# A change to a kernel

A Trainium2 kernel in raw Bass. Each change is traced through the code before it is run; then its result is given, and at the end why.

## The inputs

From the reference program:

~~~python
D_MODEL = 1024
BATCH = 1
SEQ = 1024
DEPTH = 1
GRID_W = 64
CTX_LEN = 256
MIX_W = D_MODEL
GDN_W = MIX_W // 2
GDN_DK = 128
GDN_DV = 128
GDN_HEADS = GDN_W // GDN_DV
SSM_W = MIX_W - GDN_W
SSM_HEADDIM = 64
SSM_HEADS = SSM_W // SSM_HEADDIM
SSM_GROUPS = 2
SSM_STATE = 128
SHORT_CONV = 3
CHUNK = 64
D_FF = ((8 * D_MODEL // 3 + 127) // 128) * 128
FFN_CONV = 3
EPS = 1e-6
GDN_SPLITS = (GDN_HEADS * GDN_DK, GDN_HEADS * GDN_DK, GDN_HEADS * GDN_DV, GDN_W, 2 * GDN_HEADS, 2 * GDN_HEADS)
SSM_SPLITS = (SSM_W, SSM_W, SSM_GROUPS * SSM_STATE, SSM_GROUPS * SSM_STATE, 2 * SSM_HEADS)
IN_DIM = sum(GDN_SPLITS) + sum(SSM_SPLITS)
GDN_CONV_CH = 2 * GDN_HEADS * GDN_DK + GDN_HEADS * GDN_DV
SSM_CONV_CH = SSM_W + 2 * SSM_GROUPS * SSM_STATE
D_RNN = 1024
RNN_BLOCKS = 8
RNN_BLOCK_W = D_RNN // RNN_BLOCKS
CONV_W = 4
LRU_C = 8.0
N_HEADS = 8
QK_NOPE = 128
QK_ROPE = 64
QK_DIM = QK_NOPE + QK_ROPE
V_DIM = 128
Q_LORA = 256
KV_LORA = 256
ROPE_THETA = 10000.0
Q_BLOCK = 128
def setup_inputs(seed=0):
    out = dict(first_inputs(seed))
    for name, value in second_inputs(seed + 1).items():
        if name != "x":
            out[name + "_2"] = value
    return out
def setup_inputs(seed=0):
    import zlib
    import numpy as np
    out = dict(_drawn_inputs(seed))
    spreads = {}
    factors = {'ctx': 3.374,
     'c_ctx': 3.836,
     'gdn_norm_g': 2.763,
     'ssm_conv_b': 3.003,
     'ssm_norm_g': 2.704,
     'ffn_conv_b': 3.46,
     'lru_ba_2': 64.0,
     'lru_bx_2': 38.251,
     'q_norm_g_2': 4.246,
     'kv_norm_g_2': 2.754,
     'qk_norm_q_g_2': 4.05,
     'qk_norm_k_g_2': 4.253,
     'router_bg_2': 18.594,
     'router_be_2': 15.554,
     'conv_b_2': 4.267}
    for name, (base, spread) in spreads.items():
        noise = np.random.default_rng([zlib.crc32(name.encode()), seed]).standard_normal(out[name].shape)
        drawn = base * np.exp(spread * noise) if base else spread * noise
        out[name] = jnp.asarray(drawn.astype(out[name].dtype))
    for name, factor in factors.items():
        out[name] = (out[name] * factor).astype(out[name].dtype)
    return out
~~~

## The kernel

This version passes the check below. Parts that the changes do not touch are left out, as marked.

~~~python
import numpy as np
from contextlib import ExitStack, contextmanager
import concourse.bass as bass
from concourse import mybir
from concourse.alu_op_type import AluOpType as ALU
F32 = mybir.dt.float32
I32 = mybir.dt.int32
U32 = mybir.dt.uint32
ACT = mybir.ActivationFunctionType
AX = mybir.AxisListType
P = 128
BANK = 512
# ... lines 13 to 15 left out
NX, NC = SEQ // P, CTX // P
NT = NX + NC
T = SEQ + CTX
EPS = 1e-6
GH, SH, SG = 4, 8, 2
SP = 64
GW = GH * P
# ... lines 23 to 28 left out
NH, NOPE, ROPE, DV = 8, 128, 64, 128
QK = NOPE + ROPE
LORA = 256
LT = LORA // P
NG, EPG = 8, 8
NE = NG * EPG
# ... lines 35 to 73 left out
def stage(nc, *names):
    number = next(STAGE_NUMBERS)
    sems = [nc.alloc_semaphore(f"{n}_s{number}") for n in names]
# ... lines 77 to 79 left out
def chunks_of(total, first=0):
    out = [(0, first)] if first else []
    at = first
# ... lines 83 to 97 left out
def front(nc, S, io, x_stage, h, high, low, pj):
    GROUP, N_W, N_U, FIRST = BANK, 3, 3, 4
    with ExitStack() as ctx, stage(
# ... lines 101 to 117 left out
        with nc.Block() as block:
            @block.sync
            def _(sp):
                for t in range(NT):
                    src = io["ctx"][t * P:(t + 1) * P, :] if t < NC else io["x"][(t - NC) * P:(t - NC + 1) * P, :]
# ... lines 123 to 256 left out
        self.conv, self.feat, self.tok, self.unit, self.z, self.context = conv, feat, tok, unit, z, context
        self.chunks = WHOLE if context else WHOLE[1:]
        self.first = 0 if context else NC
# ... lines 260 to 275 left out
def projections(nc, S, io, tri, high, low, pj):
    tiles = projection_tiles()
    MODS, M0 = 4 * KT, 2 * KT
    N, RING = len(tiles), 4
# ... lines 280 to 282 left out
    turned = [m for m, t in enumerate(tiles) if t.turns]
    stored = [m for m, t in enumerate(tiles) if t.feat is not None]
    convs = [m for m, t in enumerate(tiles) if t.conv is not None]
    with ExitStack() as ctx, stage(
# ... lines 287 to 292 left out
        chunk_done, free = sems[4:7], sems[7:10]
        (convolved, activated, squared, summed, norms_taken, rooted, turn_done, turn_free) = sems[10:18]
# ... lines 295 to 306 left out
        sq = tile("sq", [P, T])
        tok = [tile(f"tok{b}", [P, NT, P]) for b in range(2)]
# ... lines 309 to 326 left out
        with nc.Block() as block:
            @block.sync
            def _(sp):
# ... lines 330 to 338 left out
                def store(m):
                    t, src = tiles[m], act_t[m % RING]
# ... lines 341 to 391 left out
            def _(pe):
# ... lines 393 to 413 left out
                def sums(m, part):
                    if m < 0 or not tiles[m].unit:
                        return
                    u = count(units, m)
                    pe.wait_ge(squared, u + 1)
                    middle = (tiles[m].first + NT) // 2
                    for a in range(*((tiles[m].first, middle), (middle, NT))[part]):
                        last = nc.tensor.matmul(ps_sum[:, u * NT + a:u * NT + a + 1], sq[:, a * P:(a + 1) * P], S.ones[:, 0:1],
                                                start=True, stop=True)
                    if part == 1:
                        last.then_inc(summed, 1)
# ... lines 425 to 469 left out
            def _(act):
                def taken(m, c):
                    act.wait_ge(chunk_done[c], uses_before(m, c) + 1)
                def keep_turned(m, which):
                    t = tiles[m]
                    b = count(turned, m) % 2
                    for u in which:
# ... lines 477 to 482 left out
                        if t.conv is not None and 2 * GH <= t.conv < NQKV:
                            act.wait_ge(rooted, 1)
                            for i, a in enumerate(range(a0, a1)):
                                last = nc.scalar.activation(tok[b][:, a, :], ps_t[n % 2][:, i * P:(i + 1) * P], ACT.Copy,
                                                            scale=key_norm[:, t.conv - 2 * GH, a:a + 1])
# ... lines 488 to 677 left out
        self.tok = [tile(f"tokp{j}{d}", N_TOK * P) for j in range(2)]
# ... lines 679 to 685 left out
        self.S, self.H = tile(f"S{d}", GW), tile(f"H{d}", GW)
# ... lines 687 to 691 left out
def recurrences(nc, S, acc):
    names = DIRECTION_SEMS
    with ExitStack() as ctx, stage(nc, *[f"{n}_{d}" for d in range(2) for n in names], "chain", "zeroed",
# ... lines 695 to 755 left out
        with nc.Block() as block:
# ... lines 757 to 787 left out
            def _(pe):
# ... lines 789 to 892 left out
                def from_groups(s, d):
# ... lines 894 to 896 left out
                    for g in range(SG):
                        half = slice(g * 256, (g + 1) * 256)
                        last = mm(bank[d][2][:, half], cT(s, d, g), buf[d].H[:, half], start=True, stop=True)
                    last.then_inc(sem[d].off_ready, 1)
                def to_groups(s, d):
                    if has_out(s):
                        pe.wait_ge(sem[d].yx_taken, outs(s) + 1)
                    for g in range(SG):
                        half = slice(g * 256, (g + 1) * 256)
# ... lines 906 to 969 left out
            def _(act):
# ... lines 971 to 1001 left out
                def gate_roots(n):
# ... lines 1003 to 1008 left out
                    nc.scalar.activation(ss_of(n, 4, 1), ss_of(n, 4, 1), ACT.Sqrt, bias=S.vec[:, e0:e0 + 1],
                                         scale=1.0 / GW).then_inc(g_rooted, 1)
# ... lines 1011 to 1330 left out
def mix_out(nc, S, io, acc, mix, h, w_first, ff_parts, xT, spare, stream, ps_ff):
    FIRST = SEQ // (2 * P)
    with ExitStack() as ctx, stage(nc, "in0", "in1", "w_in0", "w_in1", "w_high_done", "w_split", "x_weighted", "y_gated", "o_gated", "summed",
                                   "rooted", "inverted", "scaled", "transposed", "high_done", "low_done", "tile_done", "added",
# ... lines 1335 to 1355 left out
        sq, y_rows = sqr, [y_row, acc_sq]
        ss, st = tile("ss_mix", [P, 2, 8]), tile("st_mix", [P, FIRST])
        ps_t = [ps_ff[2 + b][:, :, :].rearrange("p a (n c) -> p (a n) c", c=P) for b in range(2)]
        ring = [ps_ff[b // 2][:, b % 2, :] for b in range(4)]
        SUMS, SPREAD = ps_t[0][:, 0, :], ps_t[1][:, 0:4, :]
# ... lines 1361 to 1366 left out
        with nc.Block() as block:
# ... lines 1368 to 1445 left out
            def _(pe):
# ... lines 1447 to 1470 left out
                def sums(c):
                    pe.wait_ge(collected, (c + 1) * (KT - 1))
                    pe.wait_ge(low_done, NX)
                    for n in range(FIRST):
                        last = mm(SUMS[:, c * FIRST + n:c * FIRST + n + 1], acc_sq[:, n * P:(n + 1) * P], S.ones[:, 0:1], start=True, stop=True)
                    last.then_inc(token_sums, 1)
# ... lines 1477 to 1510 left out
            def _(act):
# ... lines 1512 to 1518 left out
                def roots(j):
# ... lines 1520 to 1523 left out
                    nc.scalar.activation(ss[:, j % 2, 4:5], ss[:, j % 2, 4:5], ACT.Sqrt, bias=S.vec[:, e0:e0 + 1],
                                         scale=1.0 / GW).then_inc(rooted, 1)
# ... lines 1526 to 1574 left out
            def _(dve):
                link = Chain(dve, chain)
                ts, tt, stt = nc.vector.tensor_scalar, nc.vector.tensor_tensor, nc.vector.scalar_tensor_tensor
# ... lines 1578 to 1586 left out
                def inverse(j):
                    dve.wait_ge(rooted, j + 1)
                    dve.wait_ge(o_gated, j + 1)
                    nc.vector.reciprocal(ss[:, j % 2, 0:5], ss[:, j % 2, 0:5]).then_inc(inverted, 1)
# ... lines 1591 to 1611 left out
                def norm_inverse(c):
                    dve.wait_ge(n_rooted, c + 1)
                    nc.vector.reciprocal(st[:, :], st[:, :]).then_inc(n_inverted, 1)
                def norm(c):
                    dve.wait_ge(spread, c + 1)
                    for k in range(KT + 1):
                        if k < KT:
                            dve.wait_ge(x_out[k], 16 * (c + 1))
                            x = part(xT[:, k, :], c)
                            stt(x, x, S.fac[:, 2, k:k + 1], SPREAD.rearrange("p (a b) c -> p a (b c)", a=2), ALU.mult, ALU.mult).then_inc(t_done, 1)
# ... lines 1622 to 1659 left out
        self.rot, self.kr, self.factor = row("rot", 0), row("kr", 1), row("factor", 2)
        self.tok = at("tables_tok", [P, 2 * NX], first + 3 * SEQ * 4)
def feed_forward(nc, S, io, parts, h, hidden, gu, xT, u, spare, stream, ps, tables, w_head, place):
    GATED, sets = 2 * FT, 4
    PARTS = [(0, 8), (8, 7), (15, 7)]
    N = GATED + len(PARTS) * KT
# ... lines 1666 to 1676 left out
        (first, n), m = PARTS[(t - GATED) // KT], (t - GATED) % KT
        return feature_tiles(io["ffn_w_down"][first * P:(first + n) * P, :])[:, :, m * P:(m + 1) * P], n
    with ExitStack() as ctx, stage(nc, "w_in0", "w_in1", "high_taken", "w_split", "tile_done", "free0", "free1", "free2", "free3", "convolved", "activated", "zeroed", "slot_read", "hid_high", "hid_low", "x_in",
# ... lines 1680 to 1687 left out
        w_in, free = [w_in0, w_in1], [free0, free1, free2, free3]
        wait_taken = lambda eng, t: eng.wait_ge(free[t % sets], t // sets + 1)
# ... lines 1690 to 1695 left out
        st = tile("ff_stats", [P, 3, NX])
# ... lines 1697 to 1699 left out
        sums = [gu[:, 12, :], gu[:, 13, :]]
        rot, kr, factor, tok = tables.rot, tables.kr, tables.factor, tables.tok
        ang, k, z, ints = gu[:, 18, :], gu[:, 19, :], gu[:, 21, :], gu[:, 20, :].bitcast(I32)
        lat, sq = spare, place
# ... lines 1704 to 1709 left out
        SPREAD, SUMS, LAT_SUMS = ps[(N + 2) % sets], ps[(N + 3) % sets][:, 0, :], ps[(N + 3) % sets][:, 1, :]
        with nc.Block() as block:
# ... lines 1712 to 1727 left out
            def _(pool):
                def collect(m):
                    for i in range(2):
                        pool.wait_ge(squared, 2 * m + i + 1)
# ... lines 1732 to 1734 left out
                        nc.gpsimd.tensor_tensor(sums[i], a, squares[2 * (m % 2) + i], ALU.add).then_inc(collected, 1)
# ... lines 1736 to 1746 left out
                nc.gpsimd.tensor_tensor(sq[:, 1, :], sq[:, 1, :], sq[:, 2, :], ALU.add).then_inc(keys_joined, 1)
            @block.tensor
            def _(pe):
# ... lines 1750 to 1756 left out
                for t in range(N):
                    n = weights(t)[1]
                    part = (t - GATED) // KT
                    src = h if t < GATED else hidden.part(*PARTS[part])
# ... lines 1761 to 1778 left out
                def token_sums():
# ... lines 1780 to 1784 left out
                    last.then_inc(summed, 1)
# ... lines 1786 to 1851 left out
            def _(act):
# ... lines 1853 to 1863 left out
                for f in range(FT + 1):
# ... lines 1865 to 1867 left out
                    if f < FT:
# ... lines 1869 to 1872 left out
                        last.then_inc(free[2 * f % sets], 1)
# ... lines 1874 to 1876 left out
                def u_part(m):
                    act.wait_ge(u_formed, m + 1)
                    act.wait_ge(x_out[m], 16)
                    act.wait_ge(squared, 2 * m + 2)
                    nc.scalar.activation(rounded(u.high[:, m, :]), u.x[:, m, :], ACT.Copy).then_inc(u_high, 1)
                for m in range(KT):
# ... lines 1883 to 1886 left out
                    nc.scalar.activation(squares[2 * (m % 2)], xT[:, m, :], ACT.Square).then_inc(squared, 1)
                    nc.scalar.activation(squares[2 * (m % 2) + 1], xT[:, m, :], ACT.Square, scale=S.vec[:, fg + m:fg + m + 1]).then_inc(squared, 1)
                    u_part(m)
                def latent(i):
                    act.wait_ge(tile_done, N + i + 1)
                    rows, out = ROPE if i == 0 else P, lat_ps[i % 2]
                    nc.scalar.activation(halves(sq[0:rows, i, :]), out[0:rows, :, :], ACT.Square).then_inc(lat_squared, 1)
# ... lines 1894 to 1898 left out
                    nc.scalar.activation(halves(to), out[:, :, :], ACT.Copy, scale=gain).then_inc(lat_free, 1)
                latent(0)
                act.wait_ge(mean_done, 1)
                nc.scalar.activation(S.first_norm[:, :], st[:, 0, :], ACT.Sqrt).then_inc(rooted, 1)
                act.wait_ge(mean_done, 2)
                nc.scalar.activation(st[:, 1, :], st[:, 1, :], ACT.Sqrt).then_inc(rooted, 1)
                latent(1)
                act.wait_ge(reduced, 1)
                nc.scalar.activation(rot[:, :], ang, ACT.Sin).then_inc(turned, 1)
# ... lines 1908 to 1910 left out
                nc.scalar.activation(den[:, 3, :], den[:, 3, :], ACT.Sqrt).then_inc(lat_rooted, 1)
                latent(4)
            @block.vector
            def _(dve):
                link = Chain(dve, chain)
                ts, tt, stt = nc.vector.tensor_scalar, nc.vector.tensor_tensor, nc.vector.scalar_tensor_tensor
# ... lines 1917 to 1922 left out
                for f in range(FT):
# ... lines 1924 to 1939 left out
                    tt(halves(gu[:, f, :]), con[:, :, :].rearrange("p (a r) c -> p a (r c)", a=2), ps[(2 * f + 1) % sets][:, :, :],
                       ALU.mult).then_inc(free[(2 * f + 1) % sets], 1)
# ... lines 1942 to 1946 left out
                for t in range(GATED, N):
# ... lines 1948 to 1953 left out
                    stt(halves(xT[:, m, :]), ps[t % sets][:, :, :], S.mod[:, 0, 40 + m:41 + m], halves(xT[:, m, :]), ALU.mult,
                        ALU.add).then_inc(free[t % sets], 1)
                    if t >= NORM:
                        wait_taken(dve, t)
                        ts(u.x[:, m, :], xT[:, m, :], both[:, m:m + 1], None, ALU.mult).then_inc(u_formed, 1)
# ... lines 1959 to 1963 left out
                link(ts(ang, ang, S.vec[:, f0:f0 + 1], None, ALU.mult))
                link(ts(k, ang, float(1 / TWO_PI), None, ALU.mult))
                link(nc.vector.tensor_copy(ints, k))
                link(nc.vector.tensor_copy(k, ints))
                dve.wait_ge(summed, 1)
                ts(den[:, 0, :], SUMS[:, 0:NX], 1.0 / D, EPS, ALU.mult, ALU.add)
                ts(st[:, 0, :], SUMS[:, 0:NX], 1.0 / D, EPS, ALU.mult, ALU.add).then_inc(mean_done, 1)
                dve.wait_ge(rooted, 1)
                link(nc.vector.reciprocal(S.first_norm[:, :], S.first_norm[:, :]))
                link(tt(st[:, 1, :], S.first_norm[:, :], S.first_norm[:, :], ALU.mult))
                link(tt(st[:, 1, :], st[:, 1, :], SUMS[:, NX:2 * NX], ALU.mult))
                link(ts(den[:, 1, :], st[:, 1, :], 1.0 / D, EPS, ALU.mult, ALU.add))
                ts(st[:, 1, :], st[:, 1, :], 1.0 / D, EPS, ALU.mult, ALU.add).then_inc(mean_done, 1)
                dve.wait_ge(rooted, 2)
                link(nc.vector.reciprocal(st[:, 1, :], st[:, 1, :]))
                tt(st[:, 2, :], st[:, 1, :], S.first_norm[:, :], ALU.mult).then_inc(scaled, 1)
                link(tt(den[:, 0, :], den[:, 0, :], den[:, 1, :], ALU.mult))
                link(ts(den[:, 0, :], den[:, 0, :], EPS, None, ALU.mult))
                dve.wait_ge(scaled, 1)
                link(tt(den[:, 1, :], st[:, 2, :], st[:, 2, :], ALU.mult))
                for part in (PI_A, PI_B, PI_C):
                    link(stt(ang, k, -part, ang, ALU.mult, ALU.add))
                link(ts(ang, ang, S.vec[:, h0:h0 + 1], None, ALU.add))
                for _turn in range(2):
                    link(ts(k, ang, float(np.pi), -TWO_PI, ALU.is_gt, ALU.mult))
                    link(tt(ang, ang, k, ALU.add))
                    link(ts(k, ang, -float(np.pi), TWO_PI, ALU.is_lt, ALU.mult))
                    link(tt(ang, ang, k, ALU.add))
                ts(ang, ang, 3.1415925, -3.1415925, ALU.min, ALU.max).then_inc(reduced, 1)
                dve.wait_ge(spread, 1)
                nc.vector.tensor_copy(halves(factor[:, :]), SPREAD[:, :, :]).then_inc(factor_out, 1)
                dve.wait_ge(turned, 1)
                dve.wait_ge(lat_free, 1)
                tt(z, z, rot[:, :], ALU.mult).then_inc(rotated, 1)
                dve.wait_ge(folded, 1)
                dve.wait_ge(factor_out, 1)
                tt(halves(kr[:, :]), SPREAD[:, :, :], halves(factor[:, :]), ALU.mult).then_inc(kr_done, 1)
                dve.wait_ge(lat_summed, 1)
                stt(den[:, 3, :], LAT_SUMS[:, 0:NX], 1.0 / LORA, den[:, 0, :], ALU.mult, ALU.add).then_inc(lat_mean, 1)
                link(stt(den[:, 2, :], LAT_SUMS[:, NX:2 * NX], 1.0 / QK, den[:, 1, :], ALU.mult, ALU.mult))
                link(ts(tok[:, NX:2 * NX], den[:, 2, :], EPS, None, ALU.add))
                dve.wait_ge(lat_rooted, 1)
                nc.vector.reciprocal(den[:, 3, :], den[:, 3, :]).then_inc(lat_inverted, 1)
                dve.wait_ge(lat_spread, 1)
                dve.wait_ge(lat_free, LT + 1)
                for m in range(LT):
                    tt(halves(lat[:, m, :]), halves(lat[:, m, :]), SPREAD[:, :, :], ALU.mult)
                dve.wait_ge(q_summed, LT)
# ... lines 2012 to 2021 stand in the diff
    units = [(h, b) for h in range(NH) for b in BLOCK_ORDER]
# ... lines 2023 to 2043 stand in the diff
        q_n, q_r, k_n, k_r = [lambda h, i=i: qk[:, h % 2, i, :] for i in range(4)]
        half = lambda c: slice(c * BANK, (c + 1) * BANK)
        with nc.Block() as block:
            @block.sync
            def _(sp):
                for h in range(1, NH):
                    if h >= 3:
                        sp.wait_ge(unit_done, UPH * (h - 2) + 8)
                    sp.dma_start(w[h % 2][:, :, :, :], io["w_head"][h]).then_inc(w_in[h % 2], 16)
            @block.tensor
            def _(pe):
                def head_unit(h, j):
                    kind, c = HEAD_UNITS[j]
                    n = UPH * h + j
                    out, W = pj[n % 2], weights_of(h)
                    if j == 0 and h:
                        pe.wait_ge(w_in[h % 2], 16 * ((h + 1) // 2))
                    if n >= 2:
                        pe.wait_ge(free[n % 2], n // 2)
                    if kind in ("q", "q_rope", "k"):
                        i, first = {"q": (0, LT), "q_rope": (1, LT), "k": (2, 0)}[kind]
                        for m in range(LT):
                            last = nc.tensor.matmul(out[:, :], W[:, m, i, :], lat[:, first + m, half(c)], start=(m == 0), stop=(m == LT - 1))
                    elif kind == "v":
                        for t in range(4):
                            for m in range(LT):
                                at = (4 * c + t) * P
# ... lines 2071 to 2091 stand in the diff
                    if u % NX == 0:
                        pe.wait_ge(head_ready, h + 1)
                        pe.wait_ge(squared, 3 * (h + 1))
                    if u >= 2:
                        pe.wait_ge(exp_done, u - 1)
                    q_cols = slice(b * P, (b + 1) * P)
                    for at, n in chunks_of((b + 1) * P):
                        out, final = sc[u % 2][:, at:at + n], at + n == (b + 1) * P
                        nc.tensor.matmul(out, q_n(h)[:, q_cols], k_n(h)[:, at:at + n], start=True, stop=False)
                        nc.tensor.matmul(out, q_r(h)[:, q_cols], k_r(h)[:, at:at + n], start=False, stop=not final)
                    if u == 0:
                        pe.wait_ge(mask_ready, 1)
                    nc.tensor.matmul(sc[u % 2][:, q_cols], rounded(one[:, :]), rounded(mask[:, :]), start=False, stop=True).then_inc(scores_done, 1)
                def turn(u):
                    pe.wait_ge(probs_done, u + 1)
                    if u >= 1:
                        pe.wait_ge(turned_out, u)
                    for t in range(units[u][1] + 1):
                        last = nc.tensor.transpose(tr[:, t * P:(t + 1) * P], p[u % 2][:, t * P:(t + 1) * P], S.ident)
                    last.then_inc(turned, 1)
                def values(u):
                    h, b = units[u]
                    pe.wait_ge(turned_out, u + 1)
                    if u >= 1:
                        pe.wait_ge(o_copied, u)
# ... lines 2117 to 2126 stand in the diff
                    at, following = u % NX, u < U and units[u][0] + 1 < NH
                    h = units[u][0] if u < U else NH
# ... lines 2129 to 2144 stand in the diff
                        if following and at == 4:
                            pe.wait_ge(sums_taken, h + 2)
                        values(u - 1)
            @block.scalar
            def _(act):
                def head_unit(h, j):
                    kind, c = HEAD_UNITS[j]
                    n = UPH * h + j
                    src = pj[n % 2]
# ... lines 2154 to 2159 stand in the diff
                        if c == 1:
                            act.wait_ge(free[n % 2], n // 2 + 1)
                            act.sem_inc(squared, 1)
                    elif kind == "q_rope":
                        act.wait_ge(unit_done, n + 1)
                        nc.scalar.activation(sq[0:ROPE, 1, half(c)], src[0:ROPE, :], ACT.Square).then_inc(rope_squared, 1)
                        if c == 1:
# ... lines 2167 to 2172 stand in the diff
                    h, b = units[u]
                    n = (b + 1) * P
                    act.wait_ge(max_done, u + 1)
                    if u >= 2:
                        act.wait_ge(turned, u - 1)
# ... lines 2178 to 2186 stand in the diff
                        exponential(u + 1)
# ... lines 2188 to 2194 stand in the diff
                    if u >= 2:
                        act.wait_ge(pv_done, u - 1)
                    nc.scalar.activation(pT[u % 2][:, 0:n], tr[:, 0:n], ACT.Copy).then_inc(turned_out, 1)
# ... lines 2198 to 2204 stand in the diff
                link = Chain(dve, chain)
                ts, tt, stt = nc.vector.tensor_scalar, nc.vector.tensor_tensor, nc.vector.scalar_tensor_tensor
                nc.vector.tensor_copy(rounded(one[:, :]), S.ident)
                nc.vector.tensor_copy(rounded(mask[:, :]), S.mat[:, MAT["neg1"], :]).then_inc(mask_ready, 1)
                def head_unit(h, j):
                    kind, c = HEAD_UNITS[j]
                    n = UPH * h + j
                    src, done = pj[n % 2], free[n % 2]
                    if kind == "q_rope":
                        g0 = VEC["q_g_rot"][0]
                        dve.wait_ge(rope_squared, 2 * h + c + 1)
                        stt(q_r(h)[:, half(c)], src[:, :], S.vec[:, g0:g0 + 1], rot[:, half(c)], ALU.mult, ALU.mult).then_inc(done, 1)
# ... lines 2217 to 2250 stand in the diff
                        h, b = units[u]
                        n = (b + 1) * P
                        dve.wait_ge(exp_done, u + 1)
                        link(nc.vector.reciprocal(st[:, u % 2, 3:4], st[:, u % 2, 2:3]))
                        nc.vector.tensor_scalar(p[u % 2][:, 0:n], p[u % 2][:, 0:n], st[:, u % 2, 3:4], None, ALU.mult).then_inc(probs_done, 1)
                    if u + 1 < U:
                        maximum(u + 1)
                    if u % NX == 4 and u < U and h + 1 < NH:
                        take_sums(h + 1)
                    if u >= 1:
                        w_h, w_b = units[u - 1]
                        dve.wait_ge(pv_done, u)
                        nc.vector.tensor_copy(oT[:, w_h, w_b * P:(w_b + 1) * P], po[:, 0:P]).then_inc(o_copied, 1)
# ... lines 2264 to 2271 stand in the diff
    N = 7 * KT
    LAST_GATE = R + 2 * KT - 2
    def weights(t):
        if t < X:
            m, view = t // 2, (w_in2[:, :, IN2_GB:IN2_GB + D], feature_tiles(io["w_mla_o_2"]))[t % 2]
        elif t < Y:
            m, view = t - X, w_in2[:, :, IN2_X:IN2_X + D]
        elif t < R:
            m, view = t - Y, w_in2[:, :, IN2_Y:IN2_Y + D]
        elif t < W:
            m, view = (t - R) // 2, (w_in2[:, :, IN2_GA:IN2_GA + D], feature_tiles(io["w_rnn_o_2"]))[t % 2]
        else:
            m, view = t - W, feature_tiles(io["w_out_2"])
        return view[:, :, m * P:(m + 1) * P]
    def source(t):
        if t >= W:
# ... lines 2288 to 2291 left out
    with ExitStack() as ctx, stage(nc, "w_in0", "w_in1", "high_taken", "w_split", "tile_done", "free0", "free1", "o_high_done", "o_low_done",
                                   "lru_loaded", "lam_ready", "lam_exp", "lam_done", "gates_full",
                                   "sig_done", "exps_done", "mult_ready", "rooted", "scanned", "multiplied", "xr_high_done",
                                   "xr_low_done", "merged_done", "m_high_done", "m_low_done", "x_in", "spread", "router_in", "gw_ready",
                                   "x_done", "x_squared", "collected", "router_done", "expert_in", "half_done", "factor_in", "scaled", "gated", "chain") as (
            w_in0, w_in1, high_taken, w_split, tile_done, free0, free1, o_high_done, o_low_done, lru_loaded,
            lam_ready, lam_exp, lam_done, gates_full, sig_done, exps_done, mult_ready, rooted, scanned, multiplied, xr_high_done,
            xr_low_done, merged_done, m_high_done, m_low_done, x_in, spread, router_in, gw_ready, x_done, x_squared, collected, router_done, expert_in, half_done, factor_in, scaled, gated, chain):
        w_in, free = [w_in0, w_in1], [free0, free1]
        wait_taken = lambda eng, t: eng.wait_ge(free[t % 2], t // 2 + 1)
# ... lines 2302 to 2307 left out
        ps = [ctx.enter_context(nc.psum_tensor(f"ps_br{b}", [P, 2, BANK], F32)) for b in range(2)]
# ... lines 2309 to 2321 left out
        with nc.Block() as block:
# ... lines 2323 to 2363 left out
            def _(pe):
# ... lines 2365 to 2375 left out
                def sums(sq, tiles):
                    for n in tiles:
                        last = nc.tensor.matmul(token_sums[:, n:n + 1], sq[:, n * P:(n + 1) * P], S.ones[:, 0:1], start=False,
                                                stop=(sq is not acc_sq and n == NX - 1))
                    return last
# ... lines 2381 to 2393 left out
                for t in range(N):
                    if t == W - 1:
# ... lines 2396 to 2399 left out
                        last.then_inc(spread, 1)
# ... lines 2401 to 2437 left out
            def _(act):
                def unit(n):
# ... lines 2440 to 2450 left out
                    nc.scalar.activation(r(b), r(b), ACT.Tanh, scale=fac[:, 2, n:n + 1]).then_inc(exps_done, 1)
                    act.wait_ge(mult_ready, n + 1)
                    nc.scalar.activation(e2(b), e2(b), ACT.Sqrt).then_inc(rooted, 1)
# ... lines 2454 to 2493 left out
            def _(dve):
                tt, stt, ts = nc.vector.tensor_tensor, nc.vector.scalar_tensor_tensor, nc.vector.tensor_scalar
                link = Chain(dve, chain)
                def scale(t, to):
                    dve.wait_ge(tile_done, t + 1)
                    link(tt(halves(to), ps[t % 2][:, :, :], halves(factor[:, :]), ALU.mult))
                    dve.sem_inc(scaled, 1)
                    dve.sem_inc(free[t % 2], 1)
                def convolve(m):
                    dve.wait_ge(tile_done, X + m + 1)
                    tap = lambda j: S.vec[:, cw + j * KT + m:cw + j * KT + m + 1]
                    out, src = xr[:, m, :], whole(ps[m % 2][:, :, :])
# ... lines 2506 to 2511 left out
                    last.then_inc(free[m % 2], 1)
                def unit(n):
# ... lines 2514 to 2518 left out
                    dve.wait_ge(rooted, n + 1)
# ... lines 2520 to 2534 left out
                for m in range(KT):
# ... lines 2536 to 2538 left out
                    tt(halves(merged[:, m, :]), halves(row[m % 2]), ps[1][:, :, :], ALU.mult).then_inc(free[1], 1)
# ... lines 2540 to 2557 left out
                for m in range(KT):
# ... lines 2559 to 2564 left out
                    tt(halves(row[m % 2]), halves(row[m % 2]), ps[1][:, :, :], ALU.mult).then_inc(free[1], 1)
# ... lines 2566 to 2569 left out
                dve.wait_ge(spread, 1)
                fg = VEC["final_norm_g"][0]
                for m in range(KT):
# ... lines 2573 to 2584 left out
                    dve.sem_inc(free[m % 2], 1)
                    dve.sem_inc(x_done, 1)
# ... lines 2587 to 2590 left out
STATIC = NE // 2
HALF = P // 2
# ... lines 2593 to 2598 left out
QUARTERS = 4
# ... lines 2600 to 2603 left out
def experts(nc, S, io, xT, spare, w, routing, offset):
# ... lines 2605 to 2612 left out
    with ExitStack() as ctx, stage(
            nc, *[f"w13_in{n}" for n in range(6)], *[f"w2_in{n}" for n in range(6)], *[f"late_in{n}" for n in range(3)],
            *[f"x_in{n}" for n in range(3)], "y_out0", "y_out1", *[f"h_stored{t}" for t in range(NX)],
            *[f"tile_in{t}" for t in range(NX)], "turned", "rooted", "inverted", "scaled", "h_ready", "diff_ready", "exp_done", "counted", "chain", "hot_ready", "blocks_ready", "marks_ready", "spots_ready",
# ... lines 2617 to 2623 left out
        at = lambda n, shape, where, dt=F32: nc.alloc_sbuf_tensor_at(f"mo_{n}", shape, dt, offset=where)
# ... lines 2625 to 2633 left out
        tok = tile("tok", [P, QUARTERS, STATIC], U32)
# ... lines 2635 to 2652 left out
        root = tile("root", [P, 2, 2 * NX])
# ... lines 2654 to 2657 left out
        spread, starts = tile("spread", [P, NX, NG, EPG]), tile("starts", [P, NE])
        rank, whole, past, first, high = [tile(n, [P, 2 * NX]) for n in ("rank", "whole", "past", "first", "high")]
# ... lines 2660 to 2695 left out
        half = lambda a: slice(a * HALF, (a + 1) * HALF)
        unit = lambda n: io["exp_w"][n * P:(n + 1) * P, :]
        with nc.Block() as block:
# ... lines 2699 to 2747 left out
                nc.gpsimd.tensor_copy(rounded(under_tri[:, :]), S.mat[:, MAT["before"], :]).then_inc(rounded_ready, 1)
# ... lines 2749 to 2930 left out
            def _(dve):
                tt, ts, stt = nc.vector.tensor_tensor, nc.vector.tensor_scalar, nc.vector.scalar_tensor_tensor
# ... lines 2933 to 3071 left out
def build_program(nc, io):
    with ExitStack() as ctx:
        dram = lambda n, shape: nc.dram_tensor(n, shape, F32, kind="Internal").ap()
        tile = lambda n, shape, dt=F32: ctx.enter_context(nc.sbuf_tensor(n, shape, dt))
        S = Shared()
        S.mat, S.vec, S.row = tile("mat", [P, NMAT, P]), tile("vec", [P, NVEC]), tile("row", [P, NROW])
        lvl_at = nc.sbuf_base
        S.lvl = tile("lvl", [P, 2 * LEVELS + 1, SP])
        S.mod, S.fac, S.first_norm = tile("mod", [P, 2, 48]), tile("fac", [P, 3, KT]), tile("first_norm", [P, NX])
        S.query_eps = S.mod[:, 1, 2 * KT:6 * KT].rearrange("p (t h) -> p t h", h=GH)
        S.xT_dram = dram("xT_scratch", (P, KT, SEQ))
        S.z_dram = dram("z_scratch", (P, 2 * GH, SEQ))
        S.feat_dram = dram("feat_scratch", (P, N_FEAT, SLOTS * P))
        S.tok_dram = dram("tok_scratch", (P, N_TOK, SLOTS * P))
        S.small_dram = dram("small_scratch", (P, SLOTS, 2, NSMALL))
        S.rows_dram = dram("rows_scratch", (24, SLOTS * P))
        S.xn_dram = dram("xn_scratch", (SEQ, D))
        S.h_dram = dram("h_scratch", (SEQ, D))
        S.y_dram = dram("y_scratch", (2 * SEQ, D))
        S.ident, S.ones = S.mat[:, MAT["ident"], :], S.mat[:, MAT["ones"], :]
# ... lines 3092 to 3134 left out
        with features("oT") as oT, features("uT"):
            at = lambda n, where: nc.alloc_sbuf_tensor_at(n, [P, UNIT], F32, offset=where)
            w = {0: at("mo_w00", offset["oT"])}
            with nc.sbuf_tensor("tables_place", [P, 3 * SEQ + 2 * NX], F32):
                with nc.sbuf_tensor("qk", [P, 2, 4, SEQ], F32) as qk:
# ... lines 3140 to 3189 left out
    for n, to in (("qk_norm_q_g_2", "q_g"), ("qk_norm_k_g_2", "k_g")):
# ... lines 3191 to 3198 left out
    for n, (at, w) in VEC.items():
# ... lines 3200 to 3203 left out
    for n, (at, w) in ROW.items():
# ... lines 3205 to 3237 left out
def kernel(**inputs):
# ... lines 3239 to 3242 left out
    io = {n[3:-5]: nc.dram_tensor(n, v.shape, mybir.dt.from_np(v.dtype), kind="ExternalInput").ap()
          for n, v in arrays.items()}
    io["out"] = nc.dram_tensor("out_0_dram", (SEQ, D), F32, kind="ExternalOutput").ap()
# ... lines 3246 to 3248 left out
~~~

## The check

Each version is built for the chip and then run in the instruction-level simulator with its race detector on. The run must end, and the outputs must be finite and agree with the reference within bounds. A version can fail by a data race, a semaphore race, a deadlock, NaN or inf, wrong values, a read of memory that it has not written, or a refusal by the build. The simulator fills memory that was never written with NaN and refuses most reads of bytes that still belong to an earlier tile.

## Change 1, to the kernel above

~~~diff
--- before.py
+++ after.py
@@ -2012,10 +2012,11 @@
                 link(stt(den[:, 2, :], SUMS[:, 2 * NX:3 * NX], 1.0 / LORA, den[:, 0, :], ALU.mult, ALU.add))
                 link(stt(den[:, 2, :], SUMS[:, 3 * NX:4 * NX], 1.0 / LORA, den[:, 2, :], ALU.mult, ALU.add))
                 ts(tok[:, 0:NX], den[:, 2, :], EPS, None, ALU.mult)
-HEAD_UNITS = [("q", 0), ("q", 1), ("q_rope", 0), ("q_rope", 1), ("k", 0), ("k", 1), ("v", 0), ("v", 1), ("spread", 0), ("spread", 1)]
-UNITS_AT = {0: (0, 1), 1: (2, 3), 2: (4, 5), 3: (6,), 4: (7,), 5: (8, 9)}
-SUMS_AT = {2: ((5, 0, 0),), 3: ((6, 0, 4), (-6, 2, 0)), 4: ((7, 2, 4),)}
-SPREAD = HEAD_UNITS.index(("spread", 0))
+HEAD_UNITS = [("k", 0), ("k", 1), ("q", 0), ("q", 1), ("q_rope", 0), ("q_rope", 1), ("keys", 0), ("keys", 1), ("v", 0), ("v", 1)]
+UNITS_AT = {0: (0, 1), 1: (2, 3), 2: (4, 5), 3: (6, 7), 4: (8,), 5: (9,)}
+SUMS_AT = {3: 0, 4: 4}
+ROOT_AT = 4
+VALUES = HEAD_UNITS.index(("v", 0))
 BLOCK_ORDER = [7, 0, 6, 1, 5, 2, 4, 3]
 def mla_heads(nc, S, io, lat, tables, qk, oT, w_head):
     scale, UPH = float(QK) ** -0.5, len(HEAD_UNITS)
@@ -2023,21 +2024,22 @@
     rot, kr, tok = tables.rot, tables.kr, tables.tok
     U = len(units)
     with ExitStack() as ctx, stage(
-            nc, "w_in0", "w_in1", "unit_done", "free0", "free1", "rope_squared", "squared", "joined", "summed", "sums_taken", "rooted", "inverted", "head_ready", "scores_done",
+            nc, "w_in0", "w_in1", "unit_done", "free0", "free1", "rope_squared", "squared", "joined", "summed", "sums_taken", "rooted", "tok_spread", "head_ready", "scores_done",
             "max_done", "exp_done", "probs_done", "turned", "turned_out", "pv_done", "o_copied", "mask_ready", "chain") as sems:
         w_in, free = sems[0:2], sems[3:5]
         unit_done = sems[2]
-        (rope_squared, squared, joined, summed, sums_taken, rooted, inverted, head_ready, scores_done, max_done, exp_done, probs_done, turned, turned_out,
+        (rope_squared, squared, joined, summed, sums_taken, rooted, tok_spread, head_ready, scores_done, max_done, exp_done, probs_done, turned, turned_out,
          pv_done, o_copied, mask_ready, chain) = sems[5:]
         tile = lambda n, shape: ctx.enter_context(nc.sbuf_tensor(f"mh_{n}", shape, F32))
         bank = lambda n, banks=1: ctx.enter_context(nc.psum_tensor(f"mh_{n}", [P, banks * BANK], F32))
         w = [tile(f"w{b}", [P, LT, 4, P]) for b in range(2)]
         weights_of = lambda h: w_head if h == 0 else w[h % 2]
+        tok_row = oT[:, NH - 1, :]
         v = [tile(f"v{b}", [P, NX, DV]) for b in range(2)]
         sq = tile("sq", [P, 3, SEQ])
         p = [tile("p_large", [P, SEQ]), tile("p_small", [P, BANK])]
         pT = [tile("pT_large", [P, SEQ]), tile("pT_small", [P, BANK])]
-        st, norm = tile("st", [P, 2, 4]), tile("norm", [P, 2, 2 * NX])
+        st, norm = tile("st", [P, 2, 4]), tile("norm", [P, 2, NX])
         one, mask = tile("one", [P, P]), tile("mask", [P, P])
         sc = [bank("sc_large", 2), bank("sc_small")]
         tr, po, pj = bank("tr", 2), bank("po"), [bank(f"pj{b}") for b in range(2)]
@@ -2071,21 +2073,14 @@
                                 last = nc.tensor.matmul(out[:, t * P:(t + 1) * P], lat[:, m, at:at + P], W[:, m, 3, :],
                                                         start=(m == 0), stop=(m == LT - 1))
                     else:
-                        pe.wait_ge(inverted, h + 1)
-                        for t in range(4):
-                            r = NX + 4 * c + t
-                            last = nc.tensor.matmul(out[:, t * P:(t + 1) * P], norm[:, h % 2, r:r + 1].to_broadcast([P, P]), S.ident,
-                                                    start=True, stop=True)
+                        pe.wait_ge(squared, 3 * h + 1)
+                        last = nc.tensor.matmul(out[:, :], S.ones, sq[:, 2, half(c)], start=True, stop=True)
                     last.then_inc(unit_done, 1)
-                def sums(h, i, first):
-                    if i == 0:
-                        pe.wait_ge(joined, h + 1)
-                    else:
-                        pe.wait_ge(squared, 3 * (h + 1))
+                def sums(h, first):
+                    pe.wait_ge(joined, h + 1)
                     for t in range(first, first + 4):
-                        at = P + (NX if i else 0) + t
-                        last = nc.tensor.matmul(po[:, at:at + 1], sq[:, i, t * P:(t + 1) * P], S.ones[:, 0:1], start=True, stop=True)
-                    if i and first:
+                        last = nc.tensor.matmul(po[:, P + t:P + t + 1], sq[:, 0, t * P:(t + 1) * P], S.ones[:, 0:1], start=True, stop=True)
+                    if first:
                         last.then_inc(summed, 1)
                 def scores(u):
                     h, b = units[u]
@@ -2117,10 +2112,13 @@
                     for t in range(b + 1):
                         last = nc.tensor.matmul(po[:, 0:P], v[h % 2][:, t, :], pT[u % 2][:, t * P:(t + 1) * P], start=(t == 0), stop=(t == b))
                     last.then_inc(pv_done, 1)
+                for t in range(NX):
+                    last = nc.tensor.matmul(tr[:, t * P:(t + 1) * P], tok[:, NX + t:NX + t + 1].to_broadcast([P, P]), S.ident, start=True, stop=True)
+                last.then_inc(tok_spread, 1)
                 for j in range(UPH):
-                    if j == SPREAD:
-                        for i, first in ((0, 0), (0, 4), (2, 0), (2, 4)):
-                            sums(0, i, first)
+                    if j == VALUES:
+                        sums(0, 0)
+                        sums(0, 4)
                     head_unit(0, j)
                 scores(0)
                 for u in range(U + 1):
@@ -2129,16 +2127,11 @@
                     if u + 1 < U:
                         scores(u + 1)
                     if following:
+                        for j in UNITS_AT.get(at, ()):
+                            head_unit(h + 1, j)
                         if at in SUMS_AT:
                             pe.wait_ge(o_copied, u - 1)
-                        for j in UNITS_AT.get(at, ()):
-                            for unit, i, first in SUMS_AT.get(at, ()):
-                                if unit == j:
-                                    sums(h + 1, i, first)
-                            head_unit(h + 1, j)
-                            for unit, i, first in SUMS_AT.get(at, ()):
-                                if unit == -j:
-                                    sums(h + 1, i, first)
+                            sums(h + 1, SUMS_AT[at])
                     if u < U:
                         turn(u)
                     if u >= 1:
@@ -2154,6 +2147,8 @@
                     if kind in ("q", "k"):
                         i, to, g = {"q": (0, q_n, "q_g_nope"), "k": (2, k_n, "k_g_nope")}[kind]
                         act.wait_ge(unit_done, n + 1)
+                        if kind == "k" and c == 0 and h:
+                            act.wait_ge(head_ready, h)
                         nc.scalar.activation(to(h)[:, half(c)], src[:, :], ACT.Copy, scale=S.vec[:, VEC[g][0]:VEC[g][0] + 1])
                         last = nc.scalar.activation(sq[:, i, half(c)], src[:, :], ACT.Square)
                         last.then_inc(free[n % 2], 1)
@@ -2167,6 +2162,10 @@
                             act.wait_ge(rope_squared, 2 * (h + 1))
                             act.sem_inc(squared, 1)
                 def root(h):
+                    for c in range(2):
+                        n = UPH * h + HEAD_UNITS.index(("keys", c))
+                        act.wait_ge(free[n % 2], n // 2 + 1)
+                    nc.scalar.activation(sq[:, 2, :], sq[:, 2, :], ACT.Sqrt, scale=1.0 / QK).then_inc(rooted, 1)
                     act.wait_ge(sums_taken, h + 1)
                     nc.scalar.activation(norm[:, h % 2, :], norm[:, h % 2, :], ACT.Sqrt).then_inc(rooted, 1)
                 def exponential(u):
@@ -2178,9 +2177,8 @@
                     nc.scalar.activation(p[u % 2][:, 0:n], sc[u % 2][:, 0:n], ACT.Exp, bias=st[:, u % 2, 1:2],
                                          scale=norm[:, h % 2, b:b + 1], accum_out=st[:, u % 2, 2:3]).then_inc(exp_done, 1)
                 for j in range(UPH):
-                    if j == SPREAD:
-                        root(0)
                     head_unit(0, j)
+                root(0)
                 exponential(0)
                 for u in range(U):
                     if u + 1 < U:
@@ -2188,7 +2186,7 @@
                     h, b = units[u]
                     for j in UNITS_AT.get(u % NX, ()) if h + 1 < NH else ():
                         head_unit(h + 1, j)
-                    if u % NX == 4 and h + 1 < NH:
+                    if u % NX == ROOT_AT and h + 1 < NH:
                         root(h + 1)
                     n = (b + 1) * P
                     act.wait_ge(turned, u + 1)
@@ -2198,7 +2196,7 @@
             @block.gpsimd
             def _(pool):
                 for h in range(NH):
-                    pool.wait_ge(squared, 3 * h + 2)
+                    pool.wait_ge(squared, 3 * (h + 1))
                     nc.gpsimd.tensor_tensor(sq[0:ROPE, 0, :], sq[0:ROPE, 0, :], sq[0:ROPE, 1, :], ALU.add).then_inc(joined, 1)
             @block.vector
             def _(dve):
@@ -2217,34 +2215,36 @@
                     elif kind == "v":
                         dve.wait_ge(unit_done, n + 1)
                         nc.vector.tensor_copy(v[h % 2][:, 4 * c:4 * c + 4, :].rearrange("p t c -> p (t c)"), src[:, :]).then_inc(done, 1)
-                    elif kind == "spread":
-                        if c == 0:
-                            dve.wait_ge(squared, 3 * (h + 1))
+                    elif kind == "keys":
                         dve.wait_ge(unit_done, n + 1)
-                        tt(k_n(h)[:, half(c)], k_n(h)[:, half(c)], src[:, :], ALU.mult)
-                        last = tt(k_r(h)[:, half(c)], kr[:, half(c)], src[:, :], ALU.mult)
-                        last.then_inc(done, 1)
-                        if c == 1:
-                            dve.wait_ge(done, n // 2 + 1)
-                            dve.sem_inc(head_ready, 1)
+                        tt(sq[:, 2, half(c)], src[:, :], tok_row[:, half(c)], ALU.add).then_inc(done, 1)
                 def take_sums(h):
                     dve.wait_ge(summed, h + 1)
-                    stt(norm[:, h % 2, :], po[:, P:P + 2 * NX], 1.0 / QK, tok[:, :], ALU.mult, ALU.add).then_inc(sums_taken, 1)
+                    stt(norm[:, h % 2, :], po[:, P:P + NX], 1.0 / QK, tok[:, 0:NX], ALU.mult, ALU.add).then_inc(sums_taken, 1)
+                def divide_keys(h):
+                    dve.wait_ge(rooted, 2 * h + 1)
+                    link(nc.vector.reciprocal(sq[:, 2, :], sq[:, 2, :]))
+                    tt(k_n(h), k_n(h), sq[:, 2, :], ALU.mult)
+                def divide_rotary(h):
+                    tt(k_r(h), kr[:, :], sq[:, 2, :], ALU.mult).then_inc(head_ready, 1)
                 def inverse(h):
-                    dve.wait_ge(rooted, h + 1)
+                    dve.wait_ge(rooted, 2 * h + 2)
                     link(nc.vector.reciprocal(norm[:, h % 2, :], norm[:, h % 2, :]))
-                    link(ts(norm[:, h % 2, 0:NX], norm[:, h % 2, 0:NX], scale, None, ALU.mult))
-                    dve.sem_inc(inverted, 1)
+                    link(ts(norm[:, h % 2, :], norm[:, h % 2, :], scale, None, ALU.mult))
                 def maximum(u):
                     h, b = units[u]
                     dve.wait_ge(scores_done, u + 1)
                     link(nc.vector.reduce_max(st[:, u % 2, 0:1], sc[u % 2][:, 0:(b + 1) * P], AX.X))
                     stt(st[:, u % 2, 1:2], st[:, u % 2, 0:1], -1.0, norm[:, h % 2, b:b + 1], ALU.mult, ALU.mult).then_inc(max_done, 1)
+                dve.wait_ge(tok_spread, 1)
+                link(ts(tok_row, tr[:, :], float(QK), None, ALU.mult))
                 for j in range(UPH):
-                    if j == SPREAD:
+                    if j == VALUES:
                         take_sums(0)
-                        inverse(0)
                     head_unit(0, j)
+                inverse(0)
+                divide_keys(0)
+                divide_rotary(0)
                 maximum(0)
                 for u in range(U + 1):
                     if u < U:
@@ -2264,8 +2264,11 @@
                     if u < U and h + 1 < NH:
                         for j in UNITS_AT.get(u % NX, ()):
                             head_unit(h + 1, j)
-                        if u % NX == 4:
+                        if u % NX == 5:
                             inverse(h + 1)
+                            divide_keys(h + 1)
+                        elif u % NX == 6:
+                            divide_rotary(h + 1)
 def branch(nc, S, io, u, o, merged, merged_parts, xr, xr_parts, temps, xT, spare, stream, first_experts, routing, tables, gw):
     w_in2 = feature_tiles(io["w_in_2"])
     G, X, Y, R, W = 0, 2 * KT, 3 * KT, 4 * KT, 6 * KT
~~~

### Trace

1. Diff inventory.
- Constants: `HEAD_UNITS` becomes k, k, q, q, q_rope, q_rope, keys, keys, v, v (still 10, so `UPH` = 10). `UNITS_AT`, `SUMS_AT`, `ROOT_AT` and `VALUES` change.
- Semaphores: `inverted` goes, `tok_spread` comes; positions in the tuple match.
- Tiles: `tok_row = oT[:, NH - 1, :]`; `norm` shrinks to [P, 2, NX].
- PE: the keys unit multiplies `S.ones` by `sq[:, 2, half(c)]`; `sums` handles only `sq[:, 0]`; a prologue writes `tr`; loop order changes.
- ACT: a `head_ready` wait before k; `root` takes two square roots.
- Pool: waits for `3 * (h + 1)`.
- DVE: keys add, `divide_keys`, `divide_rotary`, `inverse`, the `tok_row` prologue.
- The `block.sync` weight loader is printed and is in no hunk.

2. Prologue. PE writes 8 x 128 = 1024 columns of `tr` (two banks), each matmul inside one bank, incrementing `tok_spread` on the last. DVE waits for it, then writes `tok_row` as QK times the token term, linked. The next writer of `tr` is `turn(0)`, behind `probs_done` 1, which DVE increments later. That closes the reuse of `tr`.

3. Arithmetic of the keys. Sum of k squared plus QK·tok, then `ACT.Sqrt, scale=1.0 / QK`, gives sqrt(sum/QK + tok), the former value. The reciprocal multiplies `k_n` and `kr`. The query side uses `tok[:, 0:NX]` with 1/QK as before, and the scale is still applied. The values agree.

4. Does the `squared` numbering hold? ACT increments it once per k, q and q_rope pair, now in that order. Keys waits for 3h+1 (k done). Pool waits for 3h+3, which includes q and q_rope. Scores wait for 3(h+1). For h = 0 these are 1, 3, 3; for h = 7 they are 22, 24, 24. All match.

5. Reuse of `sq[:, 2]`. PE reads half c, then DVE overwrites it after `unit_done` n+1. ACT's root waits for `free[0]` and `free[1]` at 5h+4: j = 0, 2, 4, 6 give four increments on `free[0]` and j = 1, 3, 5, 7 four on `free[1]`. DVE reciprocal waits for `rooted` 2h+1. The next head's k square waits for `head_ready` h, incremented by the final reader, `divide_rotary(h-1)`. Closed by `act.wait_ge(head_ready, h)`.

6. Reuse of `sq[:, 0]` and `sq[:, 1]`. The next q square follows `root` on ACT, which waited for `sums_taken`; that follows `summed` and `joined`. Ordered.

7. Bank `po`. At position 3, u = 3, PE waits for `o_copied` 2, after values(1) was copied; at u = 4 it waits for 3. values(3) follows `sums_taken` h+2. The single-shot sums are complete before a later start flag clears bits, and the Trainium skill's PSUM page says only bits are cleared, so the data columns survive.

8. Can positions 3 and 4 deadlock? PE at u = 4 issues scores(5) first, then unit 8, which needs the j = 6 release from DVE's iteration 3, then the second sums. DVE does probs(4), maximum(5), `take_sums`; ACT does exponential(5), then root. Every needed increment lies earlier in its queue. No cycle.

9. `rooted` 2h+2 gates `inverse` at position 5, before maximum of the next head at position 7. `divide_rotary` at position 6 comes after both v copies, so `head_ready` also covers `v`. `tok_row` is last read for head 7 at position 3 of head 6; DVE writes `oT` head 7 later, after further linked DVE instructions. These hold.

10. Weights. The v units moved from j = 6, 7 to j = 8, 9. They read `W[:, m, 3, :]` from `weights_of(h)`. Who reloads those buffers? `sp.wait_ge(unit_done, UPH * (h - 2) + 8)` and then `sp.dma_start(w[h % 2][:, :, :, :], ...)`. In the old order, count 8 meant both v units of head h-2 had finished, and only the spread units, which read no weights, remained. In the new order, count 8 means only j = 0 to 7 are complete.

11. Numbers for h = 3. The wait is `unit_done` >= 18. Head 1 uses `w[1]`, and its units are n = 10 to 19. `unit_done` reaches 18 when n = 17, keys half 1, finishes at position 3 of head 0's attention. The DMA then writes all of `w[1]`, slice 3 included. Units 18 and 19 of head 1 read `w[1][:, m, 3, :]` at positions 4 and 5, after further PE waits on `o_copied`, `joined` and `probs_done`.

12. Does anything else order them? PE's only wait on the loader is `w_in[h % 2]` at j = 0 of a head, so head 1 has passed it with 16 and does not wait for head 3's load. The sync queue has no other wait: the h = 1 and h = 2 loads carry none, and for h = 3 only the count of 18. The write and reads are unordered.

13. Later heads: h = 4 waits for 28 while head 2 reads `w[0]` at n = 28, 29; h = 7 waits for 58 while head 5 reads `w[1]` at n = 58, 59. The same gap appears five times. Head 0 is spared because it reads `w_head`.

14. Weighing. Buffers, counts and values inside the compute engines close. The stale constant 8 in the loader leaves the v weights open to being overwritten, on every run, with a write enabled before the reads are issued. Wrong values for v of heads 1 to 5 could follow, but the unordered access to SBUF is met first. The forecast is a data race on `mh_w1` between the head 3 load and head 1's v matmuls.

Verdict before the run: it fails with a data race (chance of passing: 3 in 100).

### Result

The version failed with a data race.

~~~text
RaceCondition: Single-core race (core 0)
READ(mh_w1) without proper synchronization with prior op WRITE(mh_w1) that updates w_in1_s6 to 32, but this READ only waited on w_in1_s6 >= 16 since its last clear or decrement (960 increments before that are not counted). The prior op is SDMA packets on HWDGE queue of SP (qSPDynamicHW) engines 0,1,2,3,4,5,6,7,8,9,10,11,12,13,14,15 (#342 on engine 0).
Prior Instruction I-17049 :  SP DMACopy wait:S[unit_done_s6]>=18 out=[dt.float32@mh_w1_set:[[1024, 128], [1, 1024]]] in=[dt.float32@in_w_head_dram_set+393216:[[1024, 128], [1, 1024]]] queue=qSPDynamicHW mode=Copy oob_is_err=True cce_op=AluOpType.bypass single_packet=False ant_dge_precooked=True  update:S[w_in1_s6]+=16
Current Instruction I-17227 :  PE Matmult wait:S[free0_s6]>=9 out=[dt.float32@mh_pj0_set:[[512, 128], [1, 128]]] in=[dt.float32@mh_w1_set+384:[[1024, 128], [1, 128]], dt.float32@acc_set+8192:[[12288, 128], [1, 128]]] start_tensor_calc=True stop_tensor_calc=False tile_size=(128, 128) tile_position=(0, 0) 
~~~

## Trying a fix

Steps 10 to 12 found this: the current Matmult, at `free0_s6` >= 9, is n = 18, reading slice 3 at offset 384; the prior DMACopy's 18 is the stale `+ 8`. The loader must wait for all ten units, count 20; no other printed wait shares the slip.

~~~diff
--- before.py
+++ after.py
@@ -2051,5 +2051,5 @@
                 for h in range(1, NH):
                     if h >= 3:
-                        sp.wait_ge(unit_done, UPH * (h - 2) + 8)
+                        sp.wait_ge(unit_done, UPH * (h - 1))
                     sp.dma_start(w[h % 2][:, :, :, :], io["w_head"][h]).then_inc(w_in[h % 2], 16)
             @block.tensor
~~~

The load for h = 3 now waits for 20, after n = 19, the last reader of `w[1]`; the later loads wait for 30 to 60. Count 20 arrives at position 5 of head 0, well before head 3's first unit at position 0 of head 2, so no cycle forms. The patch adds no space. The remaining risk is a second fault that the early stop hid, in the `norm`, `po` or `tok_row` reuse or in left-out lines. Chance of passing: 90 in 100.

The patched version passed the check.

The pass confirms that `unit_done` at `UPH * (h - 1)` puts each load from h = 3 on behind both v units of head h - 2; it cannot prove every order in the left-out lines, and the patched version was not run on a chip. The patch cures the fault. It gives up the part of the load that could overlap those two units, which was never safe, and keeps the whole reordering.

## Why change 1 failed

The rule behind the message is that a DMA's write and another engine's read of the same bytes need a wait that orders one after the other; here the later load must wait for the reads. PE's wait for a head's own load, counted by `w_in`, does not hold back the next load into the same buffer; only the loader's `unit_done` wait does.

Before the change, "v" stood at positions 6 and 7 of `HEAD_UNITS`, so a count of 8 covered every unit that reads weights.

A chip would be exposed too: the Trainium skill's architecture overview calls unsynchronised access to the same memory a real hazard, and here head 3 weights may reach head 1's v (not run).

The trace in hindsight. The trace's forecast was right. Steps 10 to 12 decided it, and the message confirms the buffer, the count and the slice, with unit 18 as the reader. Step 13 recounts correctly: the loads for h = 3 to 7 give five gaps, with counts from 18 to 58. The patched version's pass supports the closures in steps 2 to 9 on the simulator only. The trace named no second fault, and the run showed none.

To carry over. When units are reordered behind a counting semaphore, recompute every wait that encodes a position in the list, including waits in engine blocks that the diff leaves alone, and check that the count still covers the last reader of each buffer.
